# A change to a kernel

A Trainium2 kernel in Tile. Each change is traced through the code before it is run; then its result is given, and at the end why.

## The inputs

From the reference program:

~~~python
D_MODEL = 1024
BATCH = 1
SEQ = 256
DEPTH = 2
N_A_LAYERS = DEPTH // 2
N_B_LAYERS = DEPTH - N_A_LAYERS
HEAD_DIM = 64
SB_HEADS = D_MODEL // HEAD_DIM
NSA_HEADS = D_MODEL // HEAD_DIM
NSA_KV_HEADS = 4
NSA_GROUP = NSA_HEADS // NSA_KV_HEADS
N_BRANCHES = 3
ROPE_DIMS = HEAD_DIM // 4
ROPE_THETA = 500000.0
D_FF = -(-8 * D_MODEL // (3 * 256)) * 256
Q_BLOCK = 128
SEL_Q_BLOCK = 64
CMP_BLOCK = 32
CMP_STRIDE = 16
CMP_HIDDEN = 4 * HEAD_DIM
SEL_BLOCK = 64
N_SEL = 8
N_LOCAL_SEL = 2
WINDOW = 512
EPS = 1e-6
NEG = -1e30
FORCE = 1e4
kernel_name = 'hybrid_stickbreak_nsa_yoco'
_drawn_inputs = setup_inputs
def setup_inputs(seed: int = 0) -> dict:
    key = jax.random.key(seed)
    ks = jax.random.split(key, 22)
    f32 = jnp.float32
    def dense(k, shape):
        return jax.random.normal(k, shape, f32) * shape[-2] ** -0.5
    def gain(k, shape):
        return 1.0 + 0.02 * jax.random.normal(k, shape, f32)
    H, G, Dh = NSA_HEADS, NSA_KV_HEADS, HEAD_DIM
    return {
        'x': jax.random.normal(ks[0], (BATCH, SEQ, D_MODEL), f32),
        'ffn1_norm': gain(ks[1], (DEPTH, D_MODEL)),
        'ffn1_w_in': dense(ks[2], (DEPTH, D_MODEL, 2 * D_FF)),
        'ffn1_w_out': dense(ks[3], (DEPTH, D_FF, D_MODEL)),
        'mix_norm': gain(ks[4], (DEPTH, D_MODEL)),
        'ffn2_norm': gain(ks[5], (DEPTH, D_MODEL)),
        'ffn2_w_in': dense(ks[6], (DEPTH, D_MODEL, 2 * D_FF)),
        'ffn2_w_out': dense(ks[7], (DEPTH, D_FF, D_MODEL)),
        'sb_w_qkv': dense(ks[8], (N_A_LAYERS, D_MODEL, 3 * SB_HEADS * Dh)),
        'sb_w_out': dense(ks[9], (N_A_LAYERS, SB_HEADS * Dh, D_MODEL)),
        'kv_norm': gain(ks[10], (D_MODEL,)),
        'nsa_w_kv': dense(ks[11], (D_MODEL, 2 * N_BRANCHES * G * Dh)),
        'nsa_k_norm': gain(ks[12], (N_BRANCHES, Dh)),
        'cmp_pos_k': 0.1 * jax.random.normal(ks[13], (CMP_BLOCK, Dh), f32),
        'cmp_pos_v': 0.1 * jax.random.normal(ks[14], (CMP_BLOCK, Dh), f32),
        'cmp_k_w1': dense(ks[15], (CMP_BLOCK * Dh, CMP_HIDDEN)),
        'cmp_k_w2': dense(ks[16], (CMP_HIDDEN, Dh)),
        'cmp_v_w1': dense(ks[17], (CMP_BLOCK * Dh, CMP_HIDDEN)),
        'cmp_v_w2': dense(ks[18], (CMP_HIDDEN, Dh)),
        'nsa_w_in': dense(ks[19], (N_B_LAYERS, D_MODEL, H * Dh + N_BRANCHES * H)),
        'nsa_q_norm': gain(ks[20], (N_B_LAYERS, Dh)),
        'nsa_w_out': dense(ks[21], (N_B_LAYERS, H * Dh, D_MODEL)),
    }
def setup_inputs(seed=0):
    import zlib
    import numpy as np
    out = dict(_drawn_inputs(seed))
    spreads = {}
    factors = {'ffn1_norm': 4.698,
     'mix_norm': 4.026,
     'ffn2_norm': 5.656,
     'kv_norm': 8.0,
     'nsa_k_norm': 8.0,
     'cmp_pos_k': 8.0,
     'cmp_pos_v': 23.049,
     'nsa_q_norm': 8.0}
    for name, (base, spread) in spreads.items():
        noise = np.random.default_rng([zlib.crc32(name.encode()), seed]).standard_normal(out[name].shape)
        drawn = base * np.exp(spread * noise) if base else spread * noise
        out[name] = __import__('jax').numpy.asarray(drawn.astype(out[name].dtype))
    for name, factor in factors.items():
        out[name] = (out[name] * factor).astype(out[name].dtype)
    return out
~~~

## The kernel

This version passes the check below. Parts that the changes do not touch are left out, as marked.

~~~python
from contextlib import ExitStack
import numpy as np
import concourse.bass as bass
import concourse.tile as tile
from concourse import mybir
F32 = mybir.dt.float32
R = mybir.dt.float32r
BF = mybir.dt.bfloat16
AF = mybir.ActivationFunctionType
OP = mybir.AluOpType
AX = mybir.AxisListType
PSUM = bass.MemoryType.PSUM
P = 128
S = 256
# ... lines 15 to 22 stand in the diff
G = 4
DH = 64
NC_ = 15
EPS = 1e-6
NEG = -1e30
# ... lines 28 to 37 left out
V_G = 0
# ... lines 39 to 42 left out
V_N = V_PV + 40
Q_BLOCKS = [[0, 1], [2, 3, 4], [5, 6, 7]]
Q_COLS = [304, 384, 384]
def _head(p, hh):
    return (2 * (p // 4) + hh) * 4 + p % 4
# ... lines 48 to 66 stand in the diff
                pair, form, q = x
# ... lines 68 to 73 stand in the diff
                self.order[u] = len(self.order)
                self.loads.append(u)
                self.need.append(len(self.loads))
        self.rank = sorted(self.order, key=self.order.get)
    def raw_tile(self, u):
        if u not in self.raw:
            self.raw[u] = self.pool.tile([P, 1024], F32, tag="wraw", bufs=self.raws, name=f"wraw{u}")
        return self.raw[u]
    def load_part(self, j, parts, u):
        src = self.units[u]
        n = src.shape[-1]
        sl = slice(j * n // parts, (j + 1) * n // parts)
        self.nc.sync.dma_start(self.raw_tile(u)[:, sl], src[:, sl])
    def load(self):
        if self.nl >= len(self.loads):
            return False
# ... lines 90 to 99 stand in the diff
            if i >= self.raws and self.rank[i - self.raws] >= self.ns:
                return False
            self.load_part(0, 1, x)
        self.nl += 1
        return True
    def ahead(self, n):
        u = min(self.ns + n, len(self.units) - 1)
        while self.nl < self.need[u]:
            if not self.load():
                return
    def split_part(self, u, j, parts):
        if u not in self.hi:
            self.hi[u] = self.pool.tile([P, 1024], R, tag="wh", bufs=self.bufs, name=f"wh{u}")
            self.lo[u] = self.pool.tile([P, 1024], R, tag="wl", bufs=self.bufs, name=f"wl{u}")
        sl = slice(j * 1024 // parts, (j + 1) * 1024 // parts)
        raw = self.raw.pop(u) if j == parts - 1 else self.raw[u]
        self.nc.scalar.activation(self.hi[u][:, sl], raw[:, sl], AF.Copy)
        self.nc.vector.tensor_tensor(self.lo[u][:, sl], raw[:, sl], self.hi[u][:, sl].bitcast(F32), op=OP.subtract)
        self.ns += j == parts - 1
    def form(self, pair, form, q):
        nc, raw = self.nc, pair.raw
        if form == "12s" and q == 0:
            nc.vector.tensor_tensor(raw[0], raw[0], raw[1], op=OP.add)
        if form == "22s" and q == 0:
            nc.vector.tensor_tensor(raw[0], raw[0], raw[3], op=OP.add)
            nc.gpsimd.dma_start(raw[1], raw[3], accum_op=OP.add)
        return raw[Pair.BASE[form]][:, q * 1024:(q + 1) * 1024]
    def pump(self, slack=1, low=LOW):
        u = self.ns
        if u >= (self.limit if slack else len(self.units)) or u >= self.nd + self.bufs - slack:
            return False
        self.ahead(0)
        if self.nl < self.need[u]:
            return False
        nc = self.nc
        x = self.units[u]
        hi = self.hi[u] = self.pool.tile([P, 1024], R, tag="wh", bufs=self.bufs, name=f"wh{u}")
        lo = self.lo[u] = self.pool.tile([P, 1024], R, tag="wl", bufs=self.bufs, name=f"wl{u}")
        prio = self.tc.cur_priority
        self.tc.cur_priority = prio + low
        if isinstance(x, tuple):
            n, raw = 1024, self.form(*x)
# ... lines 142 to 149 stand in the diff
        self.ns += 1
        self.ahead(AHEAD)
        return True
    def done(self, n=1):
        self.nd += n
    def take(self):
        u = self.nt
        while self.ns < u + 1:
            assert self.pump(0)
# ... lines 159 to 168 stand in the diff
PAIRS = {k: len({x[0] for x in v if x[0] in "ABCD"}) for k, v in PLANS.items()}
PRODUCT = {"1": "11", "5": "12s", "2": "21", "6": "22s", "3": "22", "7": "12t", "4": "21s"}
def build(tc, ctx, a, out):
    nc = tc.nc
    pr = ctx.enter_context(tc.tile_pool(name="pr", bufs=1, side="right"))
    pr.tile([P, 40], F32, name="padr")
    cp = ctx.enter_context(tc.tile_pool(name="cp", bufs=1))
    wp = ctx.enter_context(tc.tile_pool(name="wp", bufs=1, side="right"))
    rp = ctx.enter_context(tc.tile_pool(name="rp", bufs=1))
# ... lines 178 to 182 left out
    def accs(name):
        return [acc(f"{name}{i}") for i in range(2)]
    def zbank(name):
        return ps.tile([P, 512], F32, tag="z", bufs=2, name=name)
# ... lines 187 to 189 left out
        nc.tensor.matmul(o, xh, wh, start=start, stop=False, skip_group_check=True)
        nc.tensor.matmul(o, xh, wl, start=False, stop=False, skip_group_check=True)
        nc.tensor.matmul(o, xl, wh, start=False, stop=stop, skip_group_check=True)
    units = []
    def add(name, n=None):
        w = a[name]
        units.extend(w[i] for i in range(w.shape[0] if n is None else n))
# ... lines 197 to 204 stand in the diff
                units.extend(blk[4 * int(j) + i] for i in n)
            elif x[0] == "c":
                units.extend(out_[2 * int(x[1:]) + i] for i in range(2))
# ... lines 208 to 214 stand in the diff
    add_ffn(1, 0)
    for i in range(2):
        units.extend(a["sbv"][j] for j in range(4 * i, 4 * i + 4))
        units.extend(a["sbqk"][j] for j in range(8 * i, 8 * i + 8))
# ... lines 219 to 238 stand in the diff
    cst = cp.tile([P, C_N], F32, name="cst")
    w2 = cp.tile([P, 2, 2, DH], F32, name="w2")
    nc.scalar.dma_start(vec[:, 0:V_KN], a["vec"][:, 0:V_KN])
    for k in range(4):
        if k < 3:
            nc.sync.dma_start(xT[:, k:k + 1 + k // 2, :], a["xT"][:, k:k + 1 + k // 2, :])
        for u in range(2):
            W.load_part(k % 2, 2, u + 2 * (k // 2))
    W.nl = 4
    nc.sync.dma_start(xT[:, 4:8, :], a["xT"][:, 4:8, :])
    W.load()
    wz = rp.tile([P, P], BF, tag="sqs", bufs=1, name="wz")
# ... lines 251 to 259 left out
    negU = cp.tile([P, P], R, name="negU")
    negO = cp.tile([P, P], R, name="negO")
    msb = cp.tile([P, P], BF, name="msb")
    mns = cp.tile([P, 320], BF, name="mns")[:, 0:288]
    def consts():
        msk = rp.tile([P, 2, S], F32, tag="hg", bufs=4, name="msk").rearrange("p a b -> p (a b)")
# ... lines 266 to 274 left out
    def square(t, hf):
        if hf == 0:
            ssq[t] = rp.tile([P, 16], F32, tag="ssq", bufs=4, name="ssq")
        sc = rp.tile([P, 512], BF, tag="sqs", bufs=1, name="sqs")
        nc.scalar.activation(sc, h[:, t, hf * 512:(hf + 1) * 512], AF.Square, accum_out=ssq[t][:, hf:hf + 1])
    def rstd(t):
        s = rp.tile([P, 16], F32, tag="rss", bufs=4, name="rss")[:, 0:1]
# ... lines 282 to 288 left out
    def split_h(src, t, hf, gi, dst):
        hg = rp.tile([P, 4, P], F32, tag="hg", bufs=4, name="hg")
        dst.parts[t, hf] = hg
        c0 = V_G + gi * 8 + hf * 4
        nc.vector.tensor_tensor(hg, src, vec[:, c0:c0 + 4].unsqueeze(2).to_broadcast([P, 4, P]), op=OP.mult)
        hi = dst[0][:, hf * 4:hf * 4 + 4, t * P:(t + 1) * P]
        lo = dst[1][:, hf * 4:hf * 4 + 4, t * P:(t + 1) * P]
        nc.scalar.activation(hi, hg, AF.Copy)
        nc.vector.tensor_tensor(lo, hg, hi.bitcast(F32), op=OP.subtract)
# ... lines 298 to 307 left out
    class HT:
        def __init__(self, name):
            self.name, self.t, self.parts = name, None, {}
        def __getitem__(self, i):
            if self.t is None:
                self.t = rp.tile([P, 2, 8, S], R, tag="hT", bufs=2, name=f"hT_{self.name}")
            return self.t[:, i]
    def tail(mm, o, fac, targets):
        rs = [None, None]
        for hf in range(2):
# ... lines 318 to 330 left out
        if targets:
            square(1, 0)
            tsplit(0, 1, targets)
# ... lines 334 to 336 left out
        if not targets:
# ... lines 338 to 341 left out
        rs[1] = rstd(1)
        return rs, [lambda: tsplit(1, 0, targets), lambda: tsplit(1, 1, targets)]
    def proj_block(n, hT, first, post, o):
        w = {}
        def piece(i, u2, t):
            if post:
                post.pop(0)()
            for u in (2 * u2, 2 * u2 + 1):
                if u not in w:
                    w[u] = W.take()
                wh, wl = w[u]
                for c in range(2):
                    k = u * 2 + c
                    mm3(o[t], hT[0][:, k, t * P:(t + 1) * P], hT[1][:, k, t * P:(t + 1) * P],
                        wh[:, c * n:(c + 1) * n], wl[:, c * n:(c + 1) * n], k == 0, k == 7)
                if t == 1:
                    W.done()
                W.pump()
        order = [(u, t) for t in range(2) for u in range(2)] if first and post else [(u, t) for u in range(2) for t in range(2)]
        return [lambda i=i, u=u, t=t: piece(i, u, t) for i, (u, t) in enumerate(order)]
    def token_diag(rs):
        d = rp.tile([P, 256], F32, tag="sqs", bufs=1, name="diag")
        for t in range(2):
            nc.vector.tensor_scalar(d[:, t * P:(t + 1) * P], ident, rs[t][:, 2:3], None, op0=OP.mult)
        return d
    def token_row(d, dst):
        p = aux("rB")
        nc.tensor.matmul(p[:, 0:256], negO.bitcast(F32), d, start=True, stop=True)
        nc.scalar.activation(dst[:, 0:256], p[:, 0:256], AF.Copy, scale=0.125)
# ... lines 371 to 395 stand in the diff
            def gtrans(j):
                p = aux("gTp")
                for c in range(2):
                    for t in range(2):
                        nc.tensor.transpose(p[:, c * 256 + t * P:c * 256 + (t + 1) * P],
                                            gs[j, t][:, c * P:(c + 1) * P], ident)
                pv = p.rearrange("p (c t) -> p c t", c=2)
                gp, c0 = part(j)
                hi, lo = gp[0][:, c0:c0 + 2, :], gp[1][:, c0:c0 + 2, :]
                nc.scalar.activation(hi, pv, AF.Copy)
                nc.vector.tensor_tensor(lo, pv, hi.bitcast(F32), op=OP.subtract)
            def twin():
                o = [accs("a"), [zbank(f"b{i}") for i in range(2)]]
                ws = []
                for u in range(4):
                    for j in range(2):
                        wh, wl = W.take()
                        ws.append((wh, wl))
                    for c in range(2):
                        k = 2 * u + c
                        for j in range(2):
                            wh, wl = [x[:, c * 512:(c + 1) * 512] for x in ws[j]]
                            for i, (x, w) in enumerate(((hT[0], wh), (hT[1], wh), (hT[0], wl))):
# ... lines 419 to 422 left out
                    W.done(2)
                    for _ in range(2):
                        W.pump()
                start()
# ... lines 427 to 453 stand in the diff
                    v.tensor_tensor(xf[1][:, i], d[i], xf[0][:, i].bitcast(F32), op=OP.subtract)
                return xf
            B, SN = {}, {}
            def product(x, m):
                i = "ABCD".index(x)
                j0 = NB - 2 * PAIRS[l] + 2 * i
                if m == 1:
                    B["a"], B["c"] = zbank("pa"), zbank("pc")
# ... lines 462 to 464 left out
                k0, t = {1: (0, 0), 2: (4, 0), 4: (4, 1)}.get(m, (0, 0))
                f = {5: 0, 6: 1, 7: 2, 3: 3}.get(m)
                for q in range(2):
                    wh, wl = W.take()
                    for c in range(2):
                        k = 2 * q + c
                        if f is None:
                            xh, xl = [hT[y][:, k0 + k, t * P:(t + 1) * P] for y in range(2)]
                        else:
                            xh, xl = [y[:, f, k, :] for y in forms[0]]
                        mm3(o, xh, xl, wh[:, c * 512:(c + 1) * 512], wl[:, c * 512:(c + 1) * 512],
                            k == 0 and m in (1, 2, 5), k == 3 and m in (2, 3, 4))
# ... lines 477 to 489 stand in the diff
                    nc.vector.tensor_tensor(SN[0], o, SN[0], op=OP.add)
                    nc.scalar.activation(SN[0], SN[0], AF.Silu, scale=rs[0][:, 0:1])
                elif m == 3:
                    nc.vector.tensor_tensor(SN[1], o, SN[1], op=OP.add)
                    gated(0, SN[1], SN[0])
                elif m == 7:
                    nc.vector.tensor_tensor(SN[2], o, SN[2], op=OP.add)
                else:
                    nc.scalar.activation(sn(3), o, AF.Silu, scale=rs[1][:, 0:1])
                    gated(1, SN[2], SN[3])
            live = {}
            def step(x):
                if x[0] == "b":
# ... lines 503 to 509 stand in the diff
                        pc.pop(0)()
                        if len(pc) < 2:
# ... lines 512 to 519 stand in the diff
                    chunk(2 * int(x[1:]))
                    chunk(2 * int(x[1:]) + 1)
                else:
                    product(x[0], int(x[1]))
            forms, oo, ws = [], [], {}
            def mm(k, t, hf, o=None):
# ... lines 526 to 528 left out
                gp, c0 = part(k // 2)
                c = c0 + k % 2
                mm3(oo[t][hf], gp[0][:, c, t * P:(t + 1) * P], gp[1][:, c, t * P:(t + 1) * P],
                    wh[:, hf * 512:hf * 512 + 512], wl[:, hf * 512:hf * 512 + 512], k == 0, k == 2 * NB - 1)
            def chunk(k):
                for t in range(2):
                    for hf in range(2):
# ... lines 536 to 560 stand in the diff
                ws[k] = W.take()
            if not targets:
                fin = [oo[1][1][:, 0:256], zbank("fin")[:, 0:256]]
                sl = slice(768, 1024)
                nc.vector.scalar_tensor_tensor(h[:, 1, sl], oo[1][1][:, 256:512], half[1], h[:, 1, sl], op0=OP.mult,
                                               op1=OP.add)
            def last(t, hf):
                if not targets and t == 1 and hf == 1:
                    for i, x in enumerate(fin):
                        for k in range(n, n + 4):
                            gp, c0 = part(k // 2)
                            c = c0 + k % 2
# ... lines 573 to 576 left out
                        nc.vector.scalar_tensor_tensor(h[:, 1, sl], x, half[1], h[:, 1, sl], op0=OP.mult, op1=OP.add)
# ... lines 578 to 583 left out
            return tail(last, oo, half, targets)
    def stick(hT, rs, post, targets):
        tc.keep_in_program_order(nc.scalar.preload_act_table_set("natural_log_exp_and_others"))
        with tc.tile_pool(name="sb", bufs=1) as sp:
            oT = [sp.tile([P, 8, S], R, name="oTh"), sp.tile([P, 8, S], R, name="oTl")]
            vp = [[sp.tile([P, 2, 4, 192], R, name=f"vp{i}{x}") for x in "hl"] for i in range(2)]
# ... lines 590 to 594 left out
            def v_evac(i, o):
                for t in range(2):
                    for hh in range(2):
                        hi, lo = [x[:, t, :, hh * 128:hh * 128 + 64] for x in vp[i]]
                        src = o[t].rearrange("p (q b d) -> p q b d", q=4, b=2)[:, :, hh, :]
                        nc.scalar.activation(hi, src, AF.Copy, scale=rs[t][:, 0:1])
                        nc.vector.scalar_tensor_tensor(lo, src, rs[t][:, 0:1], hi.bitcast(F32), op0=OP.mult,
                                                       op1=OP.subtract)
# ... lines 603 to 621 left out
            def evac(p, o):
# ... lines 623 to 625 left out
                for hh in range(2):
                    r, r2 = slice(hh * 64, hh * 64 + 64), slice(64 - hh * 64, 128 - hh * 64)
                    x = sp.tile([P, 768], R, tag=f"qkT{hh}", bufs=2, name="qkT")
                    hi = x[r, 256:768]
# ... lines 630 to 723 left out
            oo = [accs("o0"), accs("o1")]
            ws = []
            def mm(k, t, hf):
                while len(ws) <= k:
                    ws.append(W.take())
                wh, wl = ws[k]
                c = hf * 512
                mm3(oo[t][hf], oT[0][:, k, t * P:(t + 1) * P], oT[1][:, k, t * P:(t + 1) * P],
                    wh[:, c:c + 512], wl[:, c:c + 512], k == 0, k == 7)
            def chunk(k):
                for t in range(2):
                    for hf in range(2):
                        mm(k, t, hf)
                W.done()
                W.pump()
            sums(6)
            chunk(0)
            chunk(1)
            values(6)
            scores(7)
            chunk(2)
            chunk(3)
# ... lines 746 to 758 left out
            return tail(last, oo, [1.0, 1.0], targets)
    def kv_phase(hT, rs, post, st):
        kp = st["pool"]
        kD = st["kD"] = [kp.tile([P, G, 544], R, name=f"kD{x}") for x in "hl"]
# ... lines 763 to 773 stand in the diff
        sm = rp
        for x in range(2):
            nc.gpsimd.memset(V[x][:, :, :, :, 64:128].bitcast(F32), 0.0)
        prev = None
        def evac(b, o):
            for t in range(2):
                r = rs[t][:, 0:1]
                if b == 0:
                    nc.scalar.activation(KC[:, t, :], o[t], AF.Copy, scale=r)
                    continue
                nc.scalar.activation(KR[:, t, b - 1, :], o[t][:, 0:256], AF.Copy, scale=r)
                for ag in range(2):
                    src = o[t][:, 256 + ag * P:256 + (ag + 1) * P].rearrange("p (b d) -> p b d", d=64)
                    vv = V[0][:, ag, b - 1, t, :].rearrange("p (b d) -> p b d", d=64)[:, 0:3:2, :]
                    ll = V[1][:, ag, b - 1, t, :].rearrange("p (b d) -> p b d", d=64)[:, 0:3:2, :]
                    nc.scalar.activation(vv, src, AF.Copy, scale=r)
                    nc.vector.scalar_tensor_tensor(ll, src, r, vv.bitcast(F32), op0=OP.mult, op1=OP.subtract)
        for b in range(3):
            o = accs("kv")
            for i, f in enumerate(proj_block(512, hT, b == 0, post, o)):
                f()
                if b > 0 and i % 2 == 0:
                    tsplit(b - 1, i // 2, st["late"])
# ... lines 797 to 799 left out
        st["evac_last"] = lambda: evac(2, prev)
        X = {}
        def k_norm():
            sq = ksq
            kf = ta[:, 1024:2048]
            nc.gpsimd.tensor_tensor(sq, kf, kf, op=OP.mult)
            s = sm.tile([P, 16], F32, tag="kss", bufs=1, name="kss")[:, 0:16]
            nc.vector.tensor_reduce(s, sq.rearrange("p (n d) -> p n d", d=DH), axis=AX.X, op=OP.add)
            nc.vector.tensor_scalar(s, s, 1.0 / DH, EPS, op0=OP.mult, op1=OP.add)
            r = sm.tile([P, 16], F32, tag="ksr", bufs=1, name="ksr")[:, 0:16]
            nc.gpsimd.tensor_tensor(r, s, mhalf, op=OP.pow)
            X["r"] = r
        def k_scale():
            kv = KR.rearrange("p t b (g d) -> p (t b g) d", d=DH)
            nc.gpsimd.tensor_tensor(kv, kv, X["r"].unsqueeze(2).to_broadcast([P, 16, DH]), op=OP.mult)
            for t in range(2):
                for b in range(2):
                    g = vec[:, V_KN + DH * (b + 1):V_KN + DH * (b + 2)]
                    v = KR[:, t, b, :].rearrange("p (g d) -> p g d", d=DH)
                    nc.gpsimd.tensor_tensor(v, v, g.unsqueeze(1).to_broadcast([P, G, DH]), op=OP.mult)
# ... lines 820 to 823 left out
        def k_trans(ag):
# ... lines 825 to 829 left out
            for hh in range(2):
                src = p[hh * 64:hh * 64 + 64, :].rearrange("p (t c) -> p t c", t=2)
                kv = [[x[d * 64:d * 64 + 64, 2 * ag + hh, :].rearrange("p (t c) -> p t c", t=2)[:, :, 0:256]
                       for d in range(2)] for x in kD]
                for d in range(2):
                    nc.scalar.activation(kv[0][d], src, AF.Copy)
                for d in range(2):
                    nc.vector.tensor_tensor(kv[1][d], src, kv[0][hh].bitcast(F32), op=OP.subtract)
        def c_trans(i, gp):
            p = aux("xtp")
            src = KC[:, :, i * 256 + gp * P:i * 256 + (gp + 1) * P].rearrange("p t (g d) -> p t g d", d=DH)
            for r in range(2):
                nc.vector.tensor_copy(dup[:, :, :, r, :], src)
            for g in range(2):
                for t in range(2):
                    nc.tensor.transpose(p[:, g * 256 + t * P:g * 256 + (t + 1) * P],
                                        dup[:, t, g, :, :].rearrange("p r d -> p (r d)"), ident)
            pv = p.rearrange("p (g s) -> p g s", g=2)
            nc.scalar.activation(xt[0:64, 2 * gp:2 * gp + 2, :], pv[0:64], AF.Copy)
# ... lines 849 to 855 stand in the diff
                for g in range(G):
                    src = xt[:, g, ch * 16:ch * 16 + 240].rearrange("p (i c two) -> p c i two", c=8, two=2)[:, :, :, 0]
                    pos = vec[:, v0 + ch * 8:v0 + ch * 8 + 8].unsqueeze(2).to_broadcast([P, 8, 15])
                    nc.gpsimd.tensor_tensor(xb[:, ch * 8:ch * 8 + 8, g, 0:15], src, pos, op=OP.add)
            xv = tb[:, 1024:2048].rearrange("p (c m) -> p c m", c=16)
            hi, lo = [X["xb"][i].rearrange("p a (b c) -> p (a b) c", c=P)[:, :, y * 64:y * 64 + 64] for y in range(2)]
            nc.scalar.activation(hi, xv, AF.Copy)
            nc.vector.tensor_tensor(lo, xv, hi.bitcast(F32), op=OP.subtract)
        def c_hidden(q):
            if q == 0:
                X["o"] = aux("hid")
            o = X["o"]
            xb_ = [X["xb"][i].rearrange("p a b -> p (a b)") for i in range(2)]
            for u in range(2 * q, 2 * q + 2):
# ... lines 870 to 876 left out
                        nc.tensor.matmul(oi, x, wh[:, w0:w0 + 256], start=k == 0 and i == 0, stop=False,
                                         skip_group_check=True)
                        nc.tensor.matmul(oi, x, wl[:, w0:w0 + 256], start=False, stop=k == 15, skip_group_check=True)
                W.done()
# ... lines 881 to 887 stand in the diff
        def c_out():
            p = aux("hidT")
            for k in range(2):
# ... lines 891 to 897 stand in the diff
            o = aux("co")
            for i in range(2):
                for k in range(2):
                    nc.tensor.matmul(o[0:64, i * 64:i * 64 + 64], hT_[:, k, i * 64:i * 64 + 64], w2[:, i, k, :],
                                     start=(k == 0), stop=(k == 1))
            co = fp.tile([64, 2, 64], F32, tag="co", bufs=1, name="co")
            nc.vector.tensor_copy(co.rearrange("p a b -> p (a b)"), o[0:64, 0:128])
            X["co"] = [co[:, 0, :], co[:, 1, :]]
        def c_key():
            co = X["co"][0]
# ... lines 908 to 910 left out
            nc.vector.tensor_reduce(s[:, 0:1], sq, axis=AX.X, op=OP.add)
            nc.vector.tensor_scalar(s[:, 0:1], s[:, 0:1], 1.0 / DH, EPS, op0=OP.mult, op1=OP.add)
            nc.gpsimd.tensor_tensor(s[:, 1:2], s[:, 0:1], mhalf[0:64, 0:1], op=OP.pow)
            kd = X["kd"] = fp.tile([64, 2, 64], F32, tag="kd", bufs=1, name="kd")
            nc.vector.scalar_tensor_tensor(kd[:, 0, :], co, s[:, 1:2], vec[0:64, V_KN:V_KN + DH], op0=OP.mult,
# ... lines 916 to 918 left out
        def c_key_t():
            p = aux("kcT")
            nc.tensor.transpose(p[:, 0:64], X["kd"].rearrange("p a b -> p (a b)"), ident[0:64, 0:64])
            pv = p[:, 0:64].rearrange("p (g i) -> p g i", g=G)
            hi, lo = [x[:, :, 256:272] for x in kD]
            nc.scalar.activation(hi, pv, AF.Copy)
            nc.vector.tensor_tensor(lo, pv, hi.bitcast(F32), op=OP.subtract)
        def c_val_t():
            p = aux("vcT")
            for ag in range(2):
                nc.tensor.matmul(p[0:64, ag * 64:ag * 64 + 64], cst[0:64, C_SEL + ag * 64:C_SEL + ag * 64 + 64],
                                 X["co"][1], start=True, stop=True)
            pv = p[0:64, 0:128].rearrange("p (a d) -> p a d", a=2)
            for i in range(2):
                for hh in range(2):
                    m = cst[0:64, C_HH + 2 * i + hh:C_HH + 2 * i + hh + 1]
                    hi, lo = [x[:, :, i, hh * 64:hh * 64 + 64] for x in vcB]
                    nc.scalar.activation(hi, pv, AF.Copy, scale=m)
                    nc.vector.scalar_tensor_tensor(lo, pv, m, hi.bitcast(F32), op0=OP.mult, op1=OP.subtract)
# ... lines 938 to 945 stand in the diff
        t1 = rp.tile([P, 8, 16], F32, tag="rp1", bufs=1, name="rp1")[0:np_, 0:n, :]
        t2 = rp.tile([P, 8, 16], F32, tag="rp2", bufs=1, name="rp2")[0:np_, 0:n, :]
        cb = c.unsqueeze(1).to_broadcast([np_, n, 16])
        eng.tensor_tensor(t1, v[:, :, 0:16], cb, op=OP.mult)
        for i, j in ((0, 8), (8, 0)):
            sb = s[:, i:i + 8].unsqueeze(1).to_broadcast([np_, n, 8])
            eng.tensor_tensor(t2[:, :, i:i + 8], v[:, :, j:j + 8], sb, op=OP.mult)
        eng.tensor_tensor(v[:, :, 0:16], t1, t2, op=OP.add)
    def nsa(hT, rs, post, targets, st):
        kD, V, vcB = st["kD"], st["V"], st["vcB"]
        tc.keep_in_program_order(nc.scalar.preload_act_table_set("natural_log_exp_and_others"))
        with tc.tile_pool(name="ns", bufs=1) as sp:
            qs = sp.tile([P, H, S], R, name="qs")
            oT = HT("o")
# ... lines 960 to 964 left out
            def q_evac(b, o):
# ... lines 966 to 969 left out
                for t in range(2):
                    ov = o[t][:, 0:n * DH].rearrange("p (n d) -> p n d", d=DH)
                    nc.vector.scalar_tensor_tensor(w[:, t, 0:n, 1, :], ov, rs[t][:, 0:1],
                                                   st["qg"].unsqueeze(1).to_broadcast([P, n, DH]),
                                                   op0=OP.mult, op1=OP.mult)
                    nc.scalar.activation(sq[:, t], ov, AF.Square, scale=rs[t][:, 0:1])
                    if b == 0:
                        nc.scalar.activation(gt[:, t, :], o[t][:, 256:304], AF.Exp, scale=rs[t][:, 2:3])
                hi, qv = w[:, :, 0:n, 0, :], w[:, :, 0:n, 1, :]
# ... lines 979 to 984 left out
                nc.vector.tensor_tensor(qv[:, :, :, 0:16], t1, t2, op=OP.add)
                nc.scalar.activation(hi.bitcast(R), qv, AF.Copy)
                nc.vector.tensor_tensor(qv, qv, hi, op=OP.subtract)
# ... lines 988 to 1015 left out
            def scores(n, banks=accs):
# ... lines 1017 to 1044 left out
                pr = Pm[n] = sp.tile([P, 768], F32, tag="P", bufs=4, name="P")
# ... lines 1046 to 1082 left out
            def ptrans(n):
                pr = Pm.pop(n)
# ... lines 1085 to 1099 left out
            def values(k):
# ... lines 1101 to 1115 left out
                hi, lo = [oT[y][:, 2 * sc:2 * sc + 2, :] for y in range(2)]
# ... lines 1117 to 1137 left out
            oo = None
# ... lines 1139 to 1146 left out
            def chunk(k):
                for t in range(2):
                    for hf in range(2):
                        mm(k, t, hf)
                W.done()
                W.pump()
# ... lines 1153 to 1156 left out
            for n in range(1, 16):
# ... lines 1158 to 1172 left out
                if n >= 12:
                    if n == 12:
                        oo = [accs("o0"), accs("o1")]
                    chunk(n - 12)
# ... lines 1177 to 1187 left out
            return tail(last, oo, [1.0, 1.0], targets)
    tc.keep_in_program_order(nc.scalar.preload_act_table_set("silu_and_others"))
    hT = HT("0")
    def split_x(k, n):
        for i in range(k, k + n):
            nc.scalar.activation(hT[0][:, i, :], xT[:, i, :], AF.Copy, scale=vec[:, i:i + 1])
            nc.vector.scalar_tensor_tensor(hT[1][:, i, :], xT[:, i, :], vec[:, i:i + 1], hT[0][:, i, :].bitcast(F32),
                                           op0=OP.mult, op1=OP.subtract)
# ... lines 1196 to 1204 left out
    W.pump(low=0)
# ... lines 1206 to 1209 left out
    nc.sync.dma_start(vec[:, V_KN:V_N], a["vec"][:, V_KN:V_N])
    nc.sync.dma_start(w2, a["w2"])
    rs = [None, None]
    def start():
        for t in range(2):
            for hf in range(2):
# ... lines 1216 to 1225 stand in the diff
    rs, post = stick(n1, rs, post, [(2, n2)])
    n3 = HT("kv")
    n4 = HT("f11")
    rs, post = ffn("f20", n2, rs, post, [(3, n3)])
    with tc.tile_pool(name="kvp", bufs=1, side="right") as kp:
        st = {"pool": kp, "late": [(4, n4)]}
        fes = ExitStack()
        fp1 = st["fp"] = fes.enter_context(ffn_pool("f11"))
        qg = st["qg"] = kp.tile([P, DH], F32, name="qg")
# ... lines 1235 to 1241 stand in the diff
    ffn("f21", n6, rs, post, [])
def _consts():
    c = np.zeros((P, C_N), np.float32)
    i = np.arange(P)
    c[:, C_ID:C_ID + P] = np.eye(P)
# ... lines 1247 to 1262 left out
    co, si = tables(np.tile(end, G))
# ... lines 1264 to 1272 left out
def _layout(x):
# ... lines 1274 to 1278 left out
    o["xT"] = cc(xx.T.reshape(8, P, S).transpose(1, 0, 2))
    def w_in(w, n):
        v = w.reshape(4, 2, P, 2, NB, 256).transpose(4, 0, 2, 1, 3, 5)[:n]
# ... lines 1282 to 1309 left out
    c0 = np.concatenate([col(0), col(1), np.array(gates)])
    c1 = np.concatenate([col(p) for p in range(2, 8)])
# ... lines 1312 to 1314 left out
    vec = np.zeros((P, V_N), np.float32)
# ... lines 1316 to 1339 left out
~~~

## The check

Each version is built for the chip and then run in the instruction-level simulator with its race detector on. The run must end, and the outputs must be finite and agree with the reference within bounds. A version can fail by a data race, a semaphore race, a deadlock, NaN or inf, wrong values, a read of memory that it has not written, or a refusal by the build. The simulator fills memory that was never written with NaN and refuses most reads of bytes that still belong to an earlier tile. Tile gives a tile its slot at its first write; tiles of one tag take their slots in the order in which the code first writes them, while other ready work may be reordered; a deadlock over slots is found when the kernel is built.

## Change 1, to the kernel above

~~~diff
--- before.py
+++ after.py
@@ -15,8 +15,8 @@
 D = 1024
 FF = 2816
 NB = FF // 256
-J1 = 6
-CMP_J = 6
+S_HID = 11
+S_KEPT = 10
 LOW = 100
 AHEAD = 9
 H = 16
@@ -48,19 +48,20 @@
 class Pair:
     FORMS = ["11", "12s", "21", "22s", "22", "12t", "21s"]
     BASE = {"11": 0, "12s": 0, "22s": 0, "21s": 0, "12t": 1, "21": 2, "22": 3}
+    USES = [["21s"], ["12t"], ["21", "22s"], ["22s", "22"]]
     NEEDS = {"11": 0, "12s": 1, "21": 2, "22s": 3, "22": 3, "12t": 3, "21s": 3}
-    def __init__(self, name, src):
-        self.name, self.src, self.raw = name, src, {}
+    def __init__(self, name, src, turn):
+        self.name, self.src, self.raw, self.at = name, src, {}, {}
+        self.slot = [3, 2, 1, 0] if turn else [0, 1, 2, 3]
 class Weights:
     def __init__(self, tc, pool, units, raws, bufs):
         self.tc, self.nc, self.pool, self.units = tc, tc.nc, pool, units
         self.raws, self.bufs = raws, bufs
         self.raw, self.hi, self.lo = {}, {}, {}
-        self.on_pool = ()
         self.kept = None
         self.limit = len(units)
         self.nl = self.ns = self.nt = self.nd = 0
-        self.loads, self.need, self.order = [], [], {}
+        self.loads, self.need, self.order, self.until = [], [], {}, {}
         seen = {}
         for u, x in enumerate(units):
             if isinstance(x, tuple):
@@ -68,6 +69,7 @@
                 if pair not in seen:
                     seen[pair] = len(self.loads)
                     self.loads += [(pair, b, y) for b in range(4) for y in range(2)]
+                pair.at[form] = u
                 y = 1 if form in ("12s", "22s") else q
                 self.need.append(seen[pair] + 2 * Pair.NEEDS[form] + y + 1)
             else:
@@ -90,10 +92,12 @@
         x = self.loads[self.nl]
         if isinstance(x, tuple):
             pair, b, q = x
-            if self.kept is None:
+            s = pair.slot[b]
+            if self.kept is None or q == 0 and self.until.get(s, -1) >= self.ns:
                 return False
             if q == 0:
-                pair.raw[b] = self.kept.tile([P, 2048], F32, tag=f"wk{b}", bufs=2 if b < 2 else 1, name=f"wk{b}{pair.name}")
+                self.until[s] = max(pair.at[x] for x in Pair.USES[b])
+                pair.raw[b] = self.kept.tile([P, 2048], F32, tag=f"wk{pair.slot[b]}", bufs=1, name=f"wk{b}{pair.name}")
             self.nc.sync.dma_start(pair.raw[b][:, q * 1024:(q + 1) * 1024], pair.src[2 * b + q])
         else:
             i = self.order[x]
@@ -142,8 +146,7 @@
         else:
             n, raw = x.shape[-1], self.raw.pop(u)
         nc.scalar.activation(hi[:, 0:n], raw[:, 0:n], AF.Copy)
-        e = nc.gpsimd if u in self.on_pool else nc.vector
-        e.tensor_tensor(lo[:, 0:n], raw[:, 0:n], hi[:, 0:n].bitcast(F32), op=OP.subtract)
+        nc.vector.tensor_tensor(lo[:, 0:n], raw[:, 0:n], hi[:, 0:n].bitcast(F32), op=OP.subtract)
         if isinstance(x, tuple) and x[1:] == ("22s", 1):
             nc.gpsimd.dma_start(x[0].raw[0], x[0].raw[2], accum_op=OP.add)
         self.tc.cur_priority = prio
@@ -159,10 +162,12 @@
         self.nt += 1
         return self.hi.pop(u), self.lo.pop(u)
 PLANS = {
-    "f10": "b2.0 g0 x b2.1 g1 A1 g2 A5 b3.0 A2 A6 b3.1 A3 b4.0 A7 b4.1 A4 B1 g3 B5 g4 c0 B2 g5 B6 c1 g6 B3 c2 B7 c3 B4 "
+    "f10": "b2.0 g0 x b2.1 g1 A1 A2 b3.0 g2 A5 b3.1 A6 b4.0 A3 A7 b4.1 A4 B1 g3 B5 g4 c0 B2 g5 B6 c1 g6 B3 c2 B7 c3 B4 "
            "c4 C1 C5 c5 g7 C2 C6 g8 c6 C3 C7 c7 C4 c8 g9 g10",
     "f20": "b0 x A1 A2 b1.0 g0 A5 b1.1 A6 b2.0 g1 A3 A7 b2.1 A4 B1 B5 g2 c0 g3 B2 B6 g4 c1 B3 B7 c2 B4 "
            "C1 C5 c3 g5 C2 C6 g6 c4 C3 C7 c5 C4 D1 D5 c6 g7 D2 D6 g8 D3 D7 c7 D4 c8 g9 g10",
+    "f11": "b0.0 s b0.1 s b1.0 s g0 b1.1 s b2.0 s g1 b2.1 s b3.0 s g2 b3.1 s g3 c0 s b4.0 s b4.1 s c1 g4 s b5.0 s b5.1 "
+           "c2 g5 s b6.0 s b6.1 x s A1 g6 A2 s c3 s A5 A6 s A3 c4 s A7 c5 A4 B1 B5 g7 c6 B2 g8 B6 B3 B7 c7 B4 c8 g9 g10",
 }
 PLANS = {k: v.split() for k, v in PLANS.items()}
 PLANS["f21"] = PLANS["f20"]
@@ -197,8 +202,13 @@
     def add_ffn(s, l):
         name = f"f{s}{l}"
         blk, out_, pr = a[f"f{s}i{l}"], a[f"f{s}o{l}"], a[f"f{s}p{l}"]
-        pairs = {}
+        pairs, sides = {}, 0
         for x in PLANS[name]:
+            if x == "s":
+                q, sides = sides - S_HID, sides + 1
+                if 0 <= q < 4:
+                    units.extend(a["cmp"][2 * q + y] for y in range(2))
+                continue
             if x[0] == "b":
                 j, _, u = x[1:].partition(".")
                 n = range(2 * int(u), 2 * int(u) + 2) if u else range(4)
@@ -208,7 +218,7 @@
             elif x[0] not in "gx":
                 if x[0] not in pairs:
                     i = "ABCD".index(x[0])
-                    pairs[x[0]] = Pair(f"{name}{i}", [pr[8 * i + y] for y in range(8)])
+                    pairs[x[0]] = Pair(f"{name}{i}", [pr[8 * i + y] for y in range(8)], i % 2)
                 units.extend((pairs[x[0]], PRODUCT[x[1]], q) for q in range(2))
         units.extend(out_[i] for i in range(2 * NB - 4, 2 * NB))
     units.extend(a["f1i0"][4 * (i % 2) + i // 2] for i in range(8))
@@ -219,20 +229,12 @@
     add("sbo")
     add_ffn(2, 0)
     add("kv")
-    f1i1 = [a["f1i1"][i] for i in range(4 * NB)]
-    units.extend(f1i1[:4 * CMP_J])
-    cw = len(units)
-    for i in range(4):
-        units.extend(a["cmp"][j] for j in range(2 * i, 2 * i + 2))
-        units.extend(f1i1[4 * CMP_J + 2 * i:4 * CMP_J + 2 * i + 2])
-    units.extend(f1i1[4 * CMP_J + 8:])
-    add("f1o1")
+    add_ffn(1, 1)
     add("nsi0"), add("nsi1")
     nso = len(units)
     add("nso")
     add_ffn(2, 1)
     W = Weights(tc, wp, units, raws=5, bufs=6)
-    W.on_pool = {cw, cw + 2}
     h = rp.tile([P, 2, D], F32, name="h")
     xT = rp.tile([P, 2, 8, S], F32, tag="hT", bufs=2, name="xT")[:, 0]
     vec = cp.tile([P, V_N], F32, name="vec")
@@ -371,25 +373,20 @@
         nc.scalar.activation(dst[:, 256:512], p[:, 0:256], AF.Copy)
     def ffn_pool(l):
         return tc.tile_pool(name=f"ffn{l}", bufs=1)
-    def ffn(l, hT, rs, post, targets, side=(), pool=None, start=None, parts=None):
+    def ffn(l, hT, rs, post, targets, side=(), pool=None, start=None, parts=None, room=None):
         side = list(side)
+        nside = len(side)
         with ExitStack() as es:
             fp = pool or es.enter_context(ffn_pool(l))
             gT, gs = {}, {}
-            plan = PLANS.get(l)
+            small = bool(side)
             def part(j):
-                if plan:
-                    if j not in gT:
-                        gT[j] = [fp.tile([P, 2, S], R, tag=f"gT{x}", bufs=6, name=f"gT{x}{l}") for x in "hl"]
-                    return gT[j], 0
-                i = int(j >= J1)
-                if i not in gT:
-                    gT[i] = [fp.tile([P, 2 * (NB - J1 if i else J1), S], R, tag=f"gT{x}{i}", bufs=1,
-                                     name=f"gT{x}{i}{l}") for x in "hl"]
-                return gT[i], 2 * (j - J1 * i)
+                if j not in gT:
+                    gT[j] = [fp.tile([P, 2, S], R, tag=f"gT{x}", bufs=5 if small else 7, name=f"gT{x}{l}") for x in "hl"]
+                return gT[j], 0
             def gate(j, t, o):
-                sil = fp.tile([P, 256], F32, tag="sil", bufs=2, name="sil")
-                g = fp.tile([P, 256], F32, tag="g", bufs=5 if start else 4, name="g")
+                sil = fp.tile([P, 256], F32, tag="sil", bufs=1 if small else 2, name="sil")
+                g = fp.tile([P, 256], F32, tag="g", bufs=3 if small else 5 if start else 4, name="g")
                 nc.scalar.activation(sil, o[t][:, 0:256], AF.Silu, scale=rs[t][:, 0:1])
                 nc.vector.tensor_tensor(g, o[t][:, 256:512], sil, op=OP.mult)
                 gs[j, t] = g
@@ -427,27 +424,14 @@
                 for j in range(2):
                     for t in range(2):
                         gate(j, t, o[j])
-            def block(j, post=(), at=None):
-                o = accs("a")
-                for i, f in enumerate(proj_block(512, hT, True, post, o)):
-                    f()
-                    if i == 2:
-                        gate(j, 0, o)
-                    if i == 1 and side:
-                        side.pop(0)()
-                    if i in at:
-                        at[i]()
-                if side:
-                    side.pop(0)()
-                gate(j, 1, o)
             def xforms(A):
                 v = nc.vector
-                d = [fp.tile([P, 4, P], F32, tag=f"S{i}", bufs=1, name=f"xs{i}") for i in range(4)]
+                d = [A[1, 1], A[0, 0], A[1, 0], A[0, 1]]
                 v.tensor_tensor(d[0], A[1, 1], A[1, 0], op=OP.subtract)
+                v.tensor_tensor(d[2], A[0, 0], A[1, 0], op=OP.subtract)
                 v.scalar_tensor_tensor(d[1], d[0], -1.0, A[0, 0], op0=OP.mult, op1=OP.subtract)
-                v.tensor_tensor(d[2], A[0, 0], A[1, 0], op=OP.subtract)
                 v.scalar_tensor_tensor(d[3], d[1], -1.0, A[0, 1], op0=OP.mult, op1=OP.subtract)
-                t = rp.tile([P, 2, 8, S], R, tag="hT", bufs=2, name=f"xf{l}")
+                t = room() if room else rp.tile([P, 2, 8, S], R, tag="hT", bufs=2, name=f"xf{l}")
                 xf = [t[:, i].rearrange("p a b -> p (a b)").rearrange("p (f k s) -> p f k s", f=4, k=4) for i in range(2)]
                 for i in (0, 1, 3, 2):
                     nc.scalar.activation(xf[0][:, i], d[i], AF.Copy)
@@ -477,13 +461,12 @@
                     W.done()
                     W.pump()
                 def sn(i):
-                    SN[i] = fp.tile([P, 512], F32, tag=f"S{i}", bufs=1, name=f"S{i}")
+                    SN[i] = fp.tile([P, 512], F32, tag=f"S{i % 3}", bufs=1 if small else 2, name=f"S{i}")
                     return SN[i]
                 def gated(t, y, z):
-                    g = fp.tile([P, 512], F32, tag=f"G{t}", bufs=1, name="G")
-                    nc.vector.scalar_tensor_tensor(g, y, -1.0, z, op0=OP.mult, op1=OP.mult)
-                    for y in range(2):
-                        gs[j0 + y, t] = g[:, y * 256:(y + 1) * 256]
+                    nc.vector.scalar_tensor_tensor(y, y, -1.0, z, op0=OP.mult, op1=OP.mult)
+                    for i in range(2):
+                        gs[j0 + i, t] = y[:, i * 256:(i + 1) * 256]
                 if m in (1, 5, 6):
                     nc.scalar.activation(sn({1: 0, 5: 2, 6: 1}[m]), o, AF.Copy)
                 elif m == 2:
@@ -503,7 +486,7 @@
                     kind, _, u = x[1:].partition(".")
                     j = int(kind)
                     if j not in live:
-                        o = accs("a")
+                        o = [zbank(f"a{i}") for i in range(2)] if oo else accs("a")
                         live[j] = proj_block(512, hT, True, post, o), o
                     pc, o = live[j]
                     for _ in range(2 if u else 4):
@@ -512,8 +495,12 @@
                             gate(j, 1 - len(pc), o)
                 elif x[0] == "g":
                     gtrans(int(x[1:]))
+                elif x == "s":
+                    side.pop(0)()
+                    if nside - len(side) == S_KEPT + 1:
+                        W.kept = fp
                 elif x[0] == "x":
-                    forms.append(xforms(parts() if parts else hT.parts))
+                    forms.append(xforms(parts(fp) if parts else hT.parts))
                 elif x[0] == "c":
                     if not oo:
                         oo.extend([accs("o0"), accs("o1")])
@@ -536,25 +523,12 @@
                         mm(k, t, hf)
                 W.done()
                 W.pump()
-            if plan:
-                W.kept = fp
+            W.kept = None if small else fp
             if start:
                 twin()
-            if plan:
-                for x in plan:
-                    step(x)
-                W.kept = None
-            else:
-                block(0, post, {})
-                for j in range(1, NB):
-                    block(j, (), {1: lambda j=j: gtrans(j - 1)})
-                while side:
-                    side.pop(0)()
-                oo.extend([accs("o0"), accs("o1")])
-                for k in range(2 * NB - 4):
-                    chunk(k)
-                    if k == 0:
-                        gtrans(NB - 1)
+            for x in PLANS[l]:
+                step(x)
+            W.kept = None
             half = [rs[t][:, 1:2] for t in range(2)]
             n = 2 * NB - 4
             for k in range(n, n + 4):
@@ -763,11 +737,11 @@
         V = st["V"] = [kp.tile([P, 2, 2, 2, 192], R, name=f"V{x}") for x in "hl"]
         vcB = st["vcB"] = [kp.tile([64, 2, 2, P], R, name=f"vcB{x}") for x in "hl"]
         fp = st["fp"]
-        ta = fp.tile([P, 2560], F32, tag="gTh1", bufs=1, name="kva")
-        tb = fp.tile([P, 2560], F32, tag="gTl1", bufs=1, name="kvb")
+        ta = fp.tile([P, 2048], F32, tag="wk1", bufs=1, name="kva")
+        tb = fp.tile([P, 2048], F32, tag="wk3", bufs=1, name="kvb")
         KC = ta[:, 0:1024].rearrange("p (t c) -> p t c", t=2)
         KR = ta[:, 1024:2048].rearrange("p (t b c) -> p t b c", t=2, b=2)
-        dup = ta[:, 2048:2560].rearrange("p (t g r d) -> p t g r d", t=2, g=2, r=2)
+        dup = fp.tile([P, 512], F32, tag="S0", bufs=1, name="dup").rearrange("p (t g r d) -> p t g r d", t=2, g=2, r=2)
         xt = tb[:, 0:1024].rearrange("p (g s) -> p g s", g=G)
         xb = tb[:, 1024:2048].rearrange("p (c g i) -> p c g i", c=16, g=G)
         ksq = tb[:, 1024:2048]
@@ -849,7 +823,7 @@
             nc.scalar.activation(xt[64:128, 2 * gp:2 * gp + 2, 0:255], pv[64:128, :, 1:256], AF.Copy)
         def c_blocks(i):
             if i == 0:
-                X["xb"] = HT("xb")
+                X["xb"] = st["xb"] = HT("xb")
                 nc.gpsimd.memset(xb, 0.0)
             v0 = V_PK if i == 0 else V_PV
             for ch in range(2):
@@ -881,7 +855,7 @@
                 W.pump()
             if q < 3:
                 return
-            hid = X["hid"] = fp.tile([64, 512], F32, tag="hid", bufs=1, name="hid")
+            hid = X["hid"] = fp.tile([P, 512], F32, tag="S1", bufs=1, name="hid")[0:64, :]
             nc.scalar.activation(hid, o[64:128, :], AF.Copy)
             nc.vector.tensor_tensor(hid, o[0:64, :], hid, op=OP.add)
             nc.scalar.activation(hid, hid, AF.Silu)
@@ -891,7 +865,7 @@
                 for i in range(2):
                     nc.tensor.transpose(p[:, k * P + i * 64:k * P + i * 64 + 64],
                                         X["hid"][:, i * 256 + k * P:i * 256 + (k + 1) * P], ident[0:64, 0:64])
-            hT_ = X["hidT"] = fp.tile([P, 2, P], F32, tag="hid", bufs=1, name="hidT")
+            hT_ = X["hidT"] = fp.tile([P, 512], F32, tag="S1", bufs=1, name="hidT")[:, 0:256].rearrange("p (a b) -> p a b", a=2)
             nc.vector.tensor_copy(hT_.rearrange("p a b -> p (a b)"), p[:, 0:256])
         def c_out2():
             hT_ = X["hidT"]
@@ -938,8 +912,7 @@
         side = [lambda: (st["evac_last"](), c_trans(0, 0)), lambda: c_trans(0, 1), lambda: c_blocks(0), k_norm,
                 lambda: c_trans(1, 0), lambda: c_trans(1, 1), lambda: c_blocks(1), k_scale,
                 k_rope, lambda: k_trans(0), lambda: k_trans(1)]
-        while len(side) < 2 * CMP_J - 1:
-            side.append(lambda: None)
+        assert len(side) == S_HID
         side += [lambda q=q: c_hidden(q) for q in range(4)] + [lambda: None, c_out, c_out2, lambda: (c_key(), c_val_t()), c_key_t]
         return side
     def rope_on(v, np_, n, c, s, eng=nc.gpsimd):
@@ -1216,10 +1189,11 @@
                 square(t, hf)
             rs[t] = rstd(t)
         consts()
-    def x_parts():
+    def x_parts(fp):
+        xa = [fp.tile([P, 4, S], F32, name=f"xa{i}") for i in range(2)]
         for i in range(8):
-            nc.vector.tensor_scalar(xT[:, i, :], xT[:, i, :], vec[:, i:i + 1], None, op0=OP.mult)
-        return {(t, hf): xT[:, 4 * hf:4 * hf + 4, t * P:(t + 1) * P] for t in range(2) for hf in range(2)}
+            nc.vector.tensor_scalar(xa[i // 4][:, i % 4, :], xT[:, i, :], vec[:, i:i + 1], None, op0=OP.mult)
+        return {(t, hf): xa[hf][:, :, t * P:(t + 1) * P] for t in range(2) for hf in range(2)}
     n1 = HT("m0")
     rs, post = ffn("f10", hT, rs, [], [(1, n1)], start=start, parts=x_parts)
     n2 = HT("f20")
@@ -1235,7 +1209,7 @@
         nc.vector.tensor_scalar(qg, vec[:, V_QN:V_QN + DH], 0.125, None, op0=OP.mult)
         side = kv_phase(n3, rs, post, st)
         n5 = HT("m1")
-        rs, post = ffn("f11", n4, rs, post, [(5, n5)], side, fp1)
+        rs, post = ffn("f11", n4, rs, post, [(5, n5)], side, fp1, room=lambda: st["xb"].t)
         fes.close()
         n6 = HT("f21")
         rs, post = nsa(n5, rs, post, [(6, n6)], st)
~~~

### Trace

1. The hunks in the order of the diff.
 - Constants: `J1`, `CMP_J` go; `S_HID = 11`, `S_KEPT = 10` come.
 - `Pair`: `USES`, `at` and a slot map, reversed for odd pairs.
 - `load`: tags `wk0..wk3` with `bufs=1`, guarded by `until`. `on_pool` goes.
 - `PLANS`: f10 reordered, f11 added with `s` steps. `add_ffn` places the `cmp` units; f11 units now come from `add_ffn(1, 1)`.
 - `ffn`: gT bufs 5 or 7, sil, g, `S{i % 3}` bufs 1 or 2, in-place `gated`, in-place `xforms`, `room`, zbanks for b once `oo` exists.
 - `kv_phase`: `ta` in `wk1`, `tb` in `wk3`, `dup` in S0, `hid` and `hidT` in S1.
 - `x_parts`: writes new tiles `xa0`, `xa1`.

2. Does the side list match the plan? The list has 11 entries (the `assert` holds), then 4 `c_hidden`, then 5 more: 20. The f11 plan has `s` after b0.0, b0.1, b1.0, b1.1, b2.0, b2.1, b3.0, b3.1, c0, b4.0, b4.1 (11), then after g4, b5.0, g5, b6.0 (15), then after x, A2, c3, A6, c4 (20). `q, sides = sides - S_HID, sides + 1` gives q = 0..3 for the 12th to 15th `s`, exactly the four `c_hidden` calls, two units each. Counts agree.

3. Plan coverage. Only A and B occur, so PAIRS is 2 and j0 is 7 and 9; b0..b6 are direct. g0..g10 and c0..c8 each occur once, and chunks 18..21 are the last four units. The array `a["f1p1"]` comes from `_layout`, whose lines are left out, so this stays unseen.

4. Can `assert self.pump(0)` fail? In f11 `W.kept` is None until `nside - len(side) == S_KEPT + 1`, after the 11th side. Units taken before that are b0..b4 and c0, all listed before the first pair, so their loads do not wait behind a tuple. After it come the c1, c2, cmp and b5, b6 units, then A1. Pair loads then find `kept`.

5. The `until` guard. Pair A fills slots 0,1,2,3. B's b0 goes to slot 3, held until A's "22"; b1 to slot 2, until "22s"; b2 to slot 1, until "12t"; b3 to slot 0, until "21s". Every A unit precedes B1, so by the time B1 must be split each `until` is below `ns`. The unit c6 needs all eight B loads, and slot 0 opens once A4 is split, which is earlier. For C after B the map is mirrored with the same result. Values left from f20 are smaller than any later `ns`. Do these uses include the accumulate DMAs? raw[2] is read after ("22s", 1), before `ns += 1`; raw[3] last by "22"; raw[1] last by "12t"; raw[0] last by "21s". All are traced before the new tile's first write. Closed.

6. `ta` and `tb` against the weights. `ta` is read by `c_trans` (5th and 6th sides at the latest) and by `k_trans(1)`, the 11th; `tb` by `c_blocks(1)`, the 7th. `W.kept = fp` comes after the 11th. `KC` and `KR` end at 2048, so the smaller tile holds them, and `dup` has its own [P, 512] tile. Lines 908 to 910 of `c_key` are left out.

7. `S` tags in f11, one buffer each. S0: `dup` (last read by side 6), A's SN[0] until `gated(0, ...)` in A3, A's SN[3] in A4, B's SN[0] in B1. S1: `hid` at side 15, transposed in `c_out` at side 17 before `hidT` is written, `hidT` read at side 18, then A6's SN[1]. In order.

8. S2 is less simple. `gated` now leaves the result in `y`, so gs[7,1] and gs[8,1] lie in A's SN[2]. The plan runs `A4 B1 B5 g7 c6 B2 g8 B6`. B5's `sn(2)` asks for S2 before g7 and g8 have read it. Is this a cycle? The B5 copy must wait for the g8 transposes. These need gs[8,0], gs[8,1], `ident` and an aux bank, none produced by the B5 copy. On PE, B5's matmuls have their PSUM bank already; c6 reads gT and accumulates in `oo`; B2 starts its own group and adds into SN[0], in S0. The first work needing B5's bank evacuated is B3, after g8. Weight splits use wh, wl and other slots. The g7 and g8 evacuations take gT slots, with only 6, 7, 8 live among five. Other ready work may pass the waiting copy, so the wait ends. S1 is asked for at B6, after g8. No cycle is found.

9. The non-small S tags have two buffers. f20: C5 takes A's S2, read last by g4, which is before it. B6 comes before g4, but takes the second S1. f10: g5 and g6 precede C5, and B6 takes the second buffer. Closed.

10. `xforms` in place, with original values: A11 becomes A11−A10; then A10 becomes A00−A10 while A00 is untouched; A00 becomes −d0−A00; A01 becomes −d1−A01. The moved `d[2]` line precedes the overwrite of A00, so the four forms equal the old ones. Each output overlaps an input only element on element.

11. Who writes `hT.parts` for f11? `tsplit(b - 1, i // 2, st["late"])` makes four hg tiles for n4 at b = 1 and 2. hg has four buffers, and no printed line takes another hg before `x`; n5's come in `tail`. They are live and written.

12. `room` returns `st["xb"].t`, written by `c_blocks`, last read by `c_hidden(3)` at side 15; `x` follows b6.1 after it. 4·4·128 = 2048 elements match 8·256. The matmul reads and the ACT writes are on one tile, so the dependency is tracked. n4 keeps the other hT slot, which m = 1, 2, 4 still read. No further hT tile is asked for until n5's in `tail`.

13. g with three buffers: each g_j precedes b_{j+1}.1, and each b leaves two tiles. gT with five: at g3 four are live, at g6 3..6 are live. Closed.

14. PSUM. After c0 `oo` holds four acc banks, so b4..b6 use zbanks, released by `gate` before A1 asks for `pa` and `pc`. The `hid` aux bank is held from side 12 to 15 with only g5 between. The post list is empty in f11, so the piece order makes t = 0 complete at the third piece, where `gate(j, 0)` runs.

15. Space. The f10 pool was 24576+2048+5120+8192+4096+49152 = 93184 bytes; now 28672+2048+5120+12288+8192+32768 = 89088. f11 with kvp: 20480+1024+3072+6144+32768+1024 = 64512, plus kD 17408, V 12288, vcB 4096, qg 256: 98560. This is 5376 above the old f10 peak. The constant widths and the attention pools are left out, so a total against the limit cannot be formed. It is the open risk.

16. `x_parts`: every byte of `xa0` and `xa1` is written by the eight `tensor_scalar` lines before the forms read them. `xT` is then released, and the f10 form tile takes its hT slot.

17. Weighing. No certain fault is met. The riskiest new access is B5's write into S2 ahead of g7 and g8, closed by `"A4 B1 B5 g7 c6 B2 g8 B6"`, where nothing up to g8 depends on that copy. Remaining doubts are the space of f11 and the left-out layout lines. The forecast is a pass.

Verdict before the run: it passes the check (chance of passing: 77 in 100).

### Result

The version passed the check. It also gave the right result on a Trainium2 chip.

## Why change 1 passed

A near version deadlocked:

~~~text
DeadlockException: Deadlock detected!
Tile xff10_445 (needed by I-446, InstActivation from kernel.py::437) is waiting for a slot of tag 'hT' of pool 'rp' (bufs=2); all of that tag's slots are held by hT_0_120, xT_76.
Tile wk2f101_717 (needed by I-718, InstDMACopy from kernel.py::101) is waiting for a slot of tag 'wk1' of pool 'ffnf10' (bufs=1); all of that tag's slots are held by wk1f100_226.
Tile wk3f101_762 (needed by I-763, InstDMACopy from kernel.py::101) is waiting for a slot of tag 'wk0' of pool 'ffnf10' (bufs=1); all of that tag's slots are held by wk0f100_223.
[cut]
~~~

From that version to this one:

~~~diff
--- before.py
+++ after.py
@@ -501,5 +501,5 @@
                         W.kept = fp
                 elif x[0] == "x":
-                    forms.append(xforms(parts() if parts else hT.parts))
+                    forms.append(xforms(parts(fp) if parts else hT.parts))
                 elif x[0] == "c":
                     if not oo:
@@ -1190,8 +1190,9 @@
             rs[t] = rstd(t)
         consts()
-    def x_parts():
+    def x_parts(fp):
+        xa = [fp.tile([P, 4, S], F32, name=f"xa{i}") for i in range(2)]
         for i in range(8):
-            nc.vector.tensor_scalar(xT[:, i, :], xT[:, i, :], vec[:, i:i + 1], None, op0=OP.mult)
-        return {(t, hf): xT[:, 4 * hf:4 * hf + 4, t * P:(t + 1) * P] for t in range(2) for hf in range(2)}
+            nc.vector.tensor_scalar(xa[i // 4][:, i % 4, :], xT[:, i, :], vec[:, i:i + 1], None, op0=OP.mult)
+        return {(t, hf): xa[hf][:, :, t * P:(t + 1) * P] for t in range(2) for hf in range(2)}
     n1 = HT("m0")
     rs, post = ffn("f10", hT, rs, [], [(1, n1)], start=start, parts=x_parts)
~~~

The place that the message names first is the `hT` tag of pool `rp`, with two buffers, at step `x` of f10. One slot is held by `hT_0`, which A1, A2 and A4 still read. The other must come from `xT`.

The change makes `xforms` work in place: `d = [A[1, 1], A[0, 0], A[1, 0], A[0, 1]]`. The form tile's first write is the copy of `d[0]` into `xf[0]`. In the near version `x_parts` scaled `xT` in place and returned views of it, so that first write read `xT`. `xT` could not be released before a write that itself waited for its slot.

The message names this: `xff10_445` waits, and the holders are `hT_0_120` and `xT_76`. The `wk1` and `wk0` waits are likely consequences, as pair A's later products need the forms.

`xa = [fp.tile([P, 4, S], F32, name=f"xa{i}") for i in range(2)]` breaks the cycle. The eight scaling operations are the last reads of `xT`; the forms are then made inside `xa0` and `xa1`.

In the earlier passing kernel `xT` was also scaled in place, but `d` was four separate `S{i}` tiles, so `xT` became free before the form tile was written. The deciding rule, a slot taken at first write and freed after the last access, comes from the stated Tile rules and the message.

The trace in hindsight. The forecast was right. Step 16 decided it: `xT` is released after the scaling and "the f10 form tile takes its hT slot". It did not say that in-place forms in `xT` would deadlock, and step 17 ranked the S2 reuse as the riskier place.

The recount gives 20 sides, 93184 and 89088 bytes for f10, and, from the printed tiles alone, 98560 for f11 with kvp.

The pass settles the open doubts: the space of step 15, the layout of step 3, and the S2 wait of step 8. Step 8's claim about which product first needs B5's bank, step 3's `a["f1p1"]` and step 15's total rested on left-out lines.

To carry over. When a helper is changed to compute in place on its inputs, check which pool slot those inputs occupy: if its output's first write reads them and needs a slot of the same tag, the inputs must not live in the slot that has to be freed.
